# A change to a kernel

A Trainium2 kernel in Tile. Each change is traced through the code before it is run; then its result is given, and at the end why.

## The inputs

From the reference program:

~~~python
D_MODEL = 1024
BATCH = 1
SEQ = 2048
DEPTH = 1
DEC_BATCH = 8
DEC_SEQ = 4
PAST_LEN = 2048
PAGE_SIZE = 128
HEAD_DIM = 64
HEADS_PER_GROUP = 4
DIL_GROUPS = ((128, 1), (512, 4), (2048, 16))
N_DGROUPS = len(DIL_GROUPS)
ATTN_WIDTH = N_DGROUPS * HEADS_PER_GROUP * HEAD_DIM
COMB_WIDTH = HEADS_PER_GROUP * HEAD_DIM
BLOCK = 128
CHUNK = 128
SG_GROUPS = 4
SG_WIDTH = 512
SG_GROUP_DIM = SG_WIDTH // SG_GROUPS
D_FF = 4 * D_MODEL
IN_WIDTH = 3 * ATTN_WIDTH + 2 * SG_WIDTH + 2 * D_MODEL
EPS = 1e-6
NEG = -1e30
SCALE = HEAD_DIM ** -0.5
kernel_name = 'hybrid_dilated_attn_gmlp_step'
_drawn_inputs = setup_inputs
def setup_inputs(seed: int = 0) -> dict:
    key = jax.random.key(seed)
    ks = jax.random.split(key, 24)
    f32 = jnp.float32
    def nrm(k, shape, scale):
        return jax.random.normal(k, shape, f32) * scale
    def gain(k, n):
        return 1.0 + 0.05 * jax.random.normal(k, (DEPTH, n), f32)
    def cache(k, win):
        return nrm(k, (DEPTH, DEC_BATCH, min(win, PAST_LEN), 2, HEADS_PER_GROUP, HEAD_DIM), 1.0)
    return {
        'x_prompt': nrm(ks[0], (BATCH, SEQ, D_MODEL), 1.0),
        'x_sample': nrm(ks[1], (DEC_BATCH, DEC_SEQ, D_MODEL), 1.0),
        'cache_kv_w128': cache(ks[2], DIL_GROUPS[0][0]),
        'cache_kv_w512': cache(ks[3], DIL_GROUPS[1][0]),
        'cache_kv_w2048': cache(ks[4], DIL_GROUPS[2][0]),
        'norm_pre_mix': gain(ks[5], D_MODEL),
        'w_in': nrm(ks[6], (DEPTH, D_MODEL, IN_WIDTH), D_MODEL ** -0.5),
        'b_gate': nrm(ks[7], (DEPTH, 2 * D_MODEL), 0.02),
        'ln_z_g': gain(ks[8], SG_WIDTH),
        'ln_z_b': nrm(ks[9], (DEPTH, SG_WIDTH), 0.02),
        'w_spatial': nrm(ks[10], (DEPTH, SG_GROUPS, CHUNK, CHUNK), CHUNK ** -0.5),
        'b_spatial': 1.0 + nrm(ks[11], (DEPTH, SG_GROUPS, CHUNK), 0.1),
        'w_ao': nrm(ks[12], (DEPTH, COMB_WIDTH, D_MODEL), COMB_WIDTH ** -0.5),
        'w_bo': nrm(ks[13], (DEPTH, SG_WIDTH, D_MODEL), SG_WIDTH ** -0.5),
        'w_out': nrm(ks[14], (DEPTH, D_MODEL, D_MODEL), D_MODEL ** -0.5),
        'norm_post_mix': gain(ks[15], D_MODEL),
        'norm_pre_ffn': gain(ks[16], D_MODEL),
        'w_up': nrm(ks[17], (DEPTH, D_MODEL, D_FF), D_MODEL ** -0.5),
        'w_down': nrm(ks[18], (DEPTH, D_FF, D_MODEL), D_FF ** -0.5),
        'norm_post_ffn': gain(ks[19], D_MODEL),
    }
def setup_inputs(seed=0):
    import zlib
    import numpy as np
    out = dict(_drawn_inputs(seed))
    spreads = {}
    factors = {'b_gate': 8.0, 'ln_z_b': 2.879}
    for name, (base, spread) in spreads.items():
        noise = np.random.default_rng([zlib.crc32(name.encode()), seed]).standard_normal(out[name].shape)
        drawn = base * np.exp(spread * noise) if base else spread * noise
        out[name] = jnp.asarray(drawn.astype(out[name].dtype))
    for name, factor in factors.items():
        out[name] = (out[name] * factor).astype(out[name].dtype)
    return out
~~~

## The kernel

This version passes the check below. Parts that the changes do not touch are left out, as marked.

~~~python
from collections import deque
from contextlib import ExitStack, contextmanager
import numpy as np
import concourse.bass as bass
import concourse.tile as tile
from concourse import mybir
from concourse._compat import with_exitstack
F32 = mybir.dt.float32
F32R = mybir.dt.float32r
AF = mybir.ActivationFunctionType
ALU = mybir.AluOpType
AX = mybir.AxisListType.X
PSUM = bass.MemoryType.PSUM
DRAM = bass.MemoryType.DRAM
P = 128
D = 1024
SEQ = 2048
HALF = 1024
NSMP = 32
TMAX = HALF + NSMP
# ... lines 21 to 23 left out
BIG = 1.0e30
UW = 132
SPAN_T = (TMAX, HALF)
CHUNK_N = (352, 512)
KEYS = 30
SLOW = {2: (0, 1, 2), 5: (0, 1, 2)}
QUICK = {1: (0, 2), 3: (0, 1, 2), 5: (0, 2), 7: (0, 1, 2)}
KEY0 = (0, 12, 21)
# ... lines 32 to 38 stand in the diff
    ("s2", "v", ((X12, X11),)),
    ("s3", "t3", ((X21, X12),)),
    ("s1", "t1", ((X22, X21), (X12, X12))),
    ("a12", "b21", ((X11, X11),)),
    ("a22", "t4", ((X21, X21),)),
    ("s4", "b22", ((X12, X12),)),
)
SUMS = ("s1", "s2", "s3", "s4")
DIFFS = ("t1", "v", "t3", "t4")
GATE_ORDER = (
    (0, ((X12, None),)),
    (4, ((X11, X12),)),
    (2, ((X22, X12),)),
    (1, ((X22, X22), (X12, X12))),
    (5, ((X21, X22),)),
# ... lines 54 to 59 stand in the diff
    mybir.EngineType.PE, mybir.EngineType.DVE, mybir.EngineType.Activation, mybir.EngineType.Pool
)
ORDERED = ((), ENGINES, ENGINES, ENGINES[3:])
def shape_constants():
    c = np.zeros((P, C_ALL), np.float32)
    i = np.arange(P)
    c[:, C_ID : C_ID + P] = np.eye(P)
# ... lines 67 to 69 left out
    same = (q // 64) == (k // 64)
# ... lines 71 to 88 left out
def hybrid_step(ctx: ExitStack, tc: tile.TileContext, ins: dict, outs: list):
# ... lines 90 to 93 left out
    cache = [
        ins[n][0].rearrange("b i s h d -> (b i) s (h d)")
        for n in ("cache_kv_w128", "cache_kv_w512", "cache_kv_w2048")
    ]
    x_p = ins["x_prompt"][0]
    x_s = ins["x_sample"].rearrange("b t d -> (b t) d")
    yp = y_p[0]
    ys = y_s.rearrange("b t d -> (b t) d")
    w_in, w_ao, w_bo, w_out, w_up, w_down = (
        ins[n][0].rearrange("(k p) m -> p k m", p=P)
        for n in ("w_in", "w_ao", "w_bo", "w_out", "w_up", "w_down")
    )
    big = ctx.enter_context(tc.tile_pool(name="big", bufs=1))
    mp = ctx.enter_context(tc.tile_pool(name="mp", bufs=1))
    wp = ctx.enter_context(tc.tile_pool(name="wp", bufs=2))
    sm = ctx.enter_context(tc.tile_pool(name="sm", bufs=2))
    ps = ctx.enter_context(tc.tile_pool(name="ps", bufs=2, space=PSUM))
    pp = tc.tile_pool(name="pp", bufs=3, space=PSUM)
    pools, po = [pp], [pp.__enter__()]
    dr = ctx.enter_context(tc.tile_pool(name="dr", bufs=1, space=DRAM))
    act = big.tile([P, 8, 2, TMAX], F32R, name="act")
    ov = big.tile([P, 8 * TMAX], F32, name="ov")
    oa = big.tile([P, 2, 2, TMAX], F32R, name="oa")
    slots = [None] * 4
    def row(i):
        return ov[:, i * TMAX : (i + 1) * TMAX]
    def pair(j):
        return oa[:, j - 4] if j >= 4 else slots[j]
    def new_slot(j, split_pair):
        if split_pair:
            slots[j] = mp.tile([P, 2, TMAX], F32R, tag=f"slot{j}", name=f"pair{j}")
        else:
            slots[j] = mp.tile([P, 2 * TMAX], F32, tag=f"slot{j}", name=f"flat{j}")
# ... lines 127 to 146 left out
    n1_d = dr.tile([HALF, D], F32, name="n1")
    x1_d = [dr.tile([SPAN_T[s], D], F32, name=f"x1_{s}") for s in range(2)]
# ... lines 149 to 151 left out
    up_d = dr.tile([4, D // 2, 2 * D], F32, name="up_sums")
    down_d = dr.tile([4, 2 * D, D // 2], F32, name="down_sums")
    gate_d = dr.tile([4, D // 2, D], F32, name="gate_sums")
    gt_d = dr.tile([3, 4, P, 512], F32, name="gt")
# ... lines 156 to 163 left out
    def bank(kind):
        return po[0].tile([P, 512], F32, tag=kind, bufs={"g": 3, "s": 2, "u": 1}[kind], name="p" + kind)
    lanes = [deque(), deque(), deque(), deque()]
    def push(lane, gen):
        lanes[lane].append(gen)
        return gen
    @contextmanager
    def in_order(*engines):
        left = set(engines)
        with ExitStack() as held:
            for ins in reversed(list(nc.cur_bb.bb.instructions)):
                if not left:
                    break
                if ins.engine in left:
                    left.discard(ins.engine)
                    held.enter_context(tc.issue_after(ins))
            yield
    def step(lane):
        while lanes[lane]:
            try:
                with in_order(*ORDERED[lane]):
# ... lines 185 to 189 left out
    def tick(some=(0, 1, 2)):
# ... lines 191 to 202 left out
    def blocks(s, c0, n):
        out = []
        while n > 0:
            w = min(P, n)
            out.append((c0, w))
# ... lines 208 to 210 left out
    def rows_io(s, c0, n, sb, prompt, sample, store):
        k = min(n, max(0, HALF - c0))
        parts = []
        if k:
            parts.append((sb[:k], prompt[s * HALF + c0 : s * HALF + c0 + k]))
        if k < n:
            parts.append((sb[k:n], sample[c0 + k - HALF : c0 + n - HALF]))
        for a, b in parts:
# ... lines 219 to 225 left out
        raw = wp.tile([P, 8 * P], F32, tag="raw", name="raw")
# ... lines 227 to 234 left out
    def split_w(raw, o, into=None, early=False):
        if into is None:
            wh = wp.tile([P, 8 * P], F32R, tag="wh", name="wh")
            wl = wp.tile([P, 8 * P], F32R, tag="wl", name="wl")
# ... lines 239 to 246 left out
        for c in (slice(0, o // 2), slice(o // 2, o)):
            eng.tensor_tensor(wl[:, c], raw[:, c], wh[:, c].bitcast(F32), ALU.subtract)
        return wh, wl
    calls = [-3 * SUM_EVERY]
    def pace(columns):
        calls[0] += columns
        if calls[0] > SUM_EVERY:
            calls[0] -= SUM_EVERY
            step(3)
    def gemm(w, offs, rhs, n, ticks=SLOW, kind="g"):
        pace(len(offs) * n)
        pt = bank(kind)
        last = len(offs) - 1
        for i, o in enumerate(offs):
            xh, xl = rhs(i)
            for j, (a, b) in enumerate(((w[0], xh), (w[0], xl), (w[1], xh))):
                nc.tensor.matmul(
                    pt[:, :n], a[:, o : o + P], b, start=(i == 0 and j == 0), stop=(i == last and j == 2)
                )
            tick(ticks.get(i, ()))
        return pt[:, :n]
    def gemm_rows(parts, n=P):
        pt = bank("g")
        o = 0
        for terms, width in parts:
            last = len(terms) - 1
            for i, ((xh, xl), (wh, wl)) in enumerate(terms):
                for j, (a, b) in enumerate(((xh, wh), (xh, wl), (xl, wh))):
# ... lines 275 to 280 left out
    K8 = [k * P for k in range(8)]
    def act_rhs(c0, n):
        return lambda k: (act[:, k, 0, c0 : c0 + n], act[:, k, 1, c0 : c0 + n])
    def split(h, lo, src, eng):
        nc.scalar.copy(h, src)
        eng.tensor_tensor(lo, src, h.bitcast(F32), ALU.subtract)
    def rstd_of(ss, n):
        sd = sm.tile([P, 1], F32, tag="sd", bufs=4, name="sd")
        nc.scalar.activation(sd[:n], ss[:n], AF.Sqrt, bias=eps_t[:n], scale=1.0 / D)
# ... lines 290 to 292 left out
    def halves_of(xt, n, bank_of):
        for hf in range(2):
# ... lines 295 to 298 left out
            yield slice(hf * 4, hf * 4 + 4), pt.rearrange("p (k t) -> p k t", k=4)[:, :, :n]
    def bank_t():
        return ps.tile([P, 512], F32, tag="t", name="pt")
    def to_channels(xt, n, c0):
        for ks, src in halves_of(xt, n, bank_t):
            split(act[:, ks, 0, c0 : c0 + n], act[:, ks, 1, c0 : c0 + n], src, nc.vector)
            yield
    def to_h2(s, xt, n, c0):
        for ks, src in halves_of(xt, n, (lambda: bank("s")) if s == 0 else bank_t):
            st = sm.tile([P, 4, P], F32, tag="e0", name="h2")[:, :, :n]
            nc.vector.tensor_tensor(st, src, gain_ffn[:, ks].unsqueeze(2).to_broadcast([P, 4, n]), ALU.mult)
            dst = h2_d[s][ks].rearrange("k p j c -> p k j c")
            if c0 < HALF:
                nc.sync.dma_start(dst[:, :, c0 // 512, c0 % 512 : c0 % 512 + n], st)
            else:
                for j in range(2):
                    nc.sync.dma_start(dst[:, :, j, 512:], st[:, :, j * 16 : j * 16 + 16])
            yield
    def rstd_rows(x, n):
        ss = sm.tile([P, 2], F32, tag="ss2", name="ss2")
        for i in range(2):
            junk = sm.tile([P, 512], F32, tag="o4", bufs=1, name="junk")
            nc.scalar.activation(junk[:n], x[:n, i * 512 : i * 512 + 512], AF.Square, accum_out=ss[:n, i : i + 1])
        half = sm.tile([P, 1], F32, tag="sd", bufs=4, name="half")
        nc.scalar.activation(half[:n], ss[:n, 0:1], AF.Identity, bias=eps_t[:n], scale=1.0 / D)
        sd = sm.tile([P, 1], F32, tag="sd", bufs=4, name="sd")
        nc.scalar.activation(sd[:n], ss[:n, 1:2], AF.Sqrt, bias=half[:n], scale=1.0 / D)
# ... lines 326 to 328 left out
    def rstd_first(x, n):
        ss = sm.tile([P, 1], F32, tag="ss", bufs=4, name="ss")
        junk = sm.tile([P, D], F32, tag="t", bufs=1, name="junk")
# ... lines 332 to 336 left out
    def pre_mix(s, blks, gain, xts):
        for c0, n in blks:
# ... lines 339 to 344 left out
            for _ in to_channels(xts[c0], n, c0):
                pass
            yield
    def pre_mix_behind(s, gain, free):
        held = None
        for b in range(9):
            if b < 8:
                xt = sm.tile([P, D], F32, tag="x", name="xt")
# ... lines 353 to 383 left out
        ones = sm.tile([P, 512], F32, tag="e0", name="ones")[:1, :P]
# ... lines 385 to 407 left out
        raw = sm.tile([P, 4, P], F32, tag="e0", name="wsp")
# ... lines 409 to 448 left out
    def project(s, hp, g, idx, early=None):
# ... lines 450 to 506 left out
    def store_sample_rows(hp, g, smp):
# ... lines 508 to 510 left out
        st = sm.tile([NSMP, 4, P], F32, tag="e0", name="st")
        st = st[:, :3, :]
# ... lines 513 to 528 left out
    def attention(s, hp, g, idx, q, v):
        keep = (slice(7, 8), slice(1, 8, 2), slice(0, 8))[g]
        prev_at = (slice(0, 1), slice(0, 8, 2), slice(0, 8))[g]
# ... lines 532 to 536 left out
        if s == 0:
            for h in range(2):
                nc.sync.dma_start(k_keep[g][hp][:, h], units_of(slots[h][:, 1, :HALF]).bitcast(F32)[:, keep, :])
        else:
            for h in range(2):
                nc.gpsimd.dma_start(units_of(slots[h][:, 0, :HALF])[:, prev_at, :], k_keep[g][hp][:, h])
            nc.sync.dma_start(pv[:, : (1, 4, 8)[g]], v_keep[g][hp][:, 0])
# ... lines 544 to 550 left out
        if kept:
            store_units(s, g, hp, 1, kept, vt[:, keep, :])
        if s == 0:
            nc.sync.dma_start(v_keep[g][hp][:, 0], vt[:, keep, :])
# ... lines 555 to 575 left out
        def scores(u):
# ... lines 577 to 581 left out
            cs = slice(u * P, (u + 1) * P)
            for h in range(2):
                def keys(rows):
                    if not prev:
                        return slots[h][rows, 1, cs]
                    if prev[0] == "here":
                        return slots[h][rows, 1, (u - 1) * P : (u + 1) * P]
                    return slots[h][rows, :, cs]
                nc.tensor.matmul(sp[:, h, :w], qs[:, h, :], keys(slice(0, P)), start=True, stop=False)
                nc.tensor.matmul(sp[:, h, :w], qs[:, 2 + h, :], keys(slice(0, P)), start=False, stop=True)
# ... lines 592 to 600 left out
        def key_rows(units):
            st = sm.tile([P, 4, P], F32, tag="e0", name="st")[:, : len(units), :]
            for j in range(0, len(units), 2):
                two = units[j : j + 2]
                pt = ps.tile([P, 2, 2, P], F32R, tag="t", name="ptr")
                for i, u in enumerate(two):
                    for h in range(2):
                        nc.tensor.transpose(pt[:, i, h, :], slots[h][:, 1, u * P : (u + 1) * P], ident_r)
                parts = pt[:, : len(two)].bitcast(F32).rearrange("p u h (a d) -> p (u h) d a", a=2)
                nc.vector.tensor_reduce(
                    st[:, j : j + len(two), :].rearrange("p u (h d) -> p (u h) d", h=2), parts, AX, ALU.add
                )
            store_units(s, g, hp, 0, units, st)
# ... lines 614 to 624 left out
        def values(u):
            prev = prev_of(u)
            rows = [(vt if prev[0] == "here" else pv)[:, prev[1], :]] if prev else []
            rows.append(vt[:, u, :])
            tb = trans.pop(u)
            up = bank("u")[:, :P]
            for h in range(2):
                hs = slice(h * 64, h * 64 + 64)
                for e, vv in enumerate(rows):
# ... lines 634 to 658 left out
        dst = us[s][hp][:, g, :]
        if g == 0:
            nc.sync.dma_start(dst.rearrange("(u q) c -> q u c", u=8), uo)
        elif g == 1:
            d4 = dst.rearrange("(j q r) c -> q r j c", j=2, r=4)
# ... lines 664 to 666 left out
        else:
            d4 = dst.rearrange("(i u a) c -> a i u c", u=8, a=2)
            for e in range(2):
                nc.sync.dma_start(d4[e], uo[e * 64 : (e + 1) * 64])
    def merge(s, hp):
        mt = sm.tile([P, D], F32, tag="t", bufs=1, name="junk")
        def fetch(b):
            m3 = mt[:, (b % 2) * 3 * UW : (b % 2 + 1) * 3 * UW].rearrange("p (g c) -> p g c", g=3)
            nc.sync.dma_start(m3, us[s][hp][b * P : (b + 1) * P])
            return m3
        m3_next = fetch(0)
        for _ in range(6):
            yield
        for b4 in range(2):
            o4 = sm.tile([P, 512], F32, tag="o4", bufs=1, name="o4")
            for j in range(4):
# ... lines 683 to 702 left out
                o1 = o4[:, j * P : (j + 1) * P]
# ... lines 704 to 707 left out
            for _ in range(6):
                yield
            pt = ps.tile([P, 512], F32, tag="t", name="pt")
            for j in range(4):
                nc.tensor.transpose(pt[:, j * P : (j + 1) * P], o4[:, j * P : (j + 1) * P], ident)
            cs = slice(b4 * 512, b4 * 512 + 512)
            split(oa[:, hp, 0, cs], oa[:, hp, 1, cs], pt, nc.vector)
            yield
    late = {}
    def sample_attention(hp):
        if hp == 0:
            a0 = sm.tile([P, D], F32, tag="x", name="xt")
            a1 = sm.tile([P, D], F32, tag="x", name="xt")
# ... lines 721 to 726 left out
        else:
            a0 = sm.tile([P, D], F32, tag="gbc", bufs=1, name="gbc")
            q = late["t"][:, 0:512]
            U = sm.tile([P, 512], F32, tag="o4", bufs=1, name="o4")
            sc = sm.tile([P, 512], F32, tag="zs", bufs=1, name="zs")[:, :240]
            pieces = [a0[:, 0:512], a0[:, 512:1024], row(3)[:, 0:512], row(3)[:, 512:1024]]
            prods = [sm.tile([P, 512], F32, tag="e0", name="prod") for _ in range(2)]
# ... lines 734 to 737 left out
        def load_q(g):
            nc.sync.dma_start(qs[g], smp_d[g][hp][0].unsqueeze(1).to_broadcast([8, 16, 512]))
        def loads(kv):
            cs = slice(hp * P, hp * P + P)
            out = []
            for g in range(3):
                if g == 0:
                    src = cache[0][:, kv, cs].rearrange("(p i) c -> p i c", i=8)
                    for i in (0, 4):
                        out.append((g, src[:, i : i + 4, :], True, range(i, i + 4)))
                else:
                    src = cache[g][:, kv, cs].rearrange("(p i r) c -> p i r c", i=8, r=DIL[g])
                    for i in range(8):
                        out.append((g, src[:, i, :4, :], False, (KEY0[g] + i,)))
                new = smp_d[g][hp][1 + kv].unsqueeze(1).to_broadcast([8, 16, 512])
                out.append((g, new, g == 0, range(8, 12) if g == 0 else (KEY0[g] + 8,)))
            return out
        def steps(kv):
            todo, n = loads(kv), len(pieces)
            issued = 0
            for i, (g, _, shared, keys) in enumerate(todo):
                while True:
                    while issued < min(len(todo), i + n) and (hp, todo[issued][0]) in known:
                        gi, src = todo[issued][:2]
                        pc = pieces[issued % n]
                        if kv == 0 and (issued == 0 or gi != todo[issued - 1][0]):
# ... lines 764 to 769 left out
                if i == 0:
                    for _ in range(4):
                        yield None
                pc = t4(pieces[i % n])
                for j, key in enumerate(keys):
                    yield g, key, pc[:, j, :].unsqueeze(1).to_broadcast([P, 4, P]) if shared else pc
        for n, item in enumerate(steps(0)):
# ... lines 777 to 809 left out
        for item in steps(1):
# ... lines 811 to 813 left out
            n += 1
            g, key, rows = item
            pr = U if n == 0 else q if n % 2 == 0 else firsts[n // 2 % 2]
            nc.vector.tensor_tensor(
                pr.rearrange("p (t h d) -> p t h d", t=4, h=2),
                rows.rearrange("p t (h d) -> p t h d", h=2),
                sc4[:, :, :, key].unsqueeze(3).to_broadcast([P, 4, 2, 64]), ALU.mult,
            )
# ... lines 822 to 827 stand in the diff
        if n % 2:
            nc.gpsimd.tensor_tensor(U, U, pair_sum, ALU.add)
        for _ in range(5):
            yield
        pu = ps.tile([P, 512], F32, tag="t", name="pt")
        nc.tensor.matmul(pu[:8, :], b_one, U, start=True, stop=True)
        pl = bank("u")
        nc.tensor.matmul(pl[:8, :8], b_one, l, start=True, stop=True)
        rl = sm.tile([8, 8], F32, tag="sa5", bufs=1, name="rl")
        nc.vector.reciprocal(rl, pl[:8, :8])
        ot = prods[0][:8, :] if hp else sm.tile([8, 512], F32, tag="e0", name="sot")
# ... lines 839 to 846 left out
        oh, ol = (oa[:, hp, a, HALF:TMAX].rearrange("p (b t) -> p b t", t=4) for a in range(2))
        split(oh, ol, src, nc.vector)
    def sample_branch():
        smp2 = late["t"][:, 512:].rearrange("p (i m t) -> p i m t", i=2, m=8)
        tt = slice(HALF, TMAX)
        wk = []
        for k in range(2):
            t = sm.tile([P, D], F32, tag="x", name="xt")
            nc.sync.dma_start(t, w_ao[:, k])
            wk.append(t)
        yield
        o = sm.tile([P, 3, NSMP], F32, tag="smp", name="smp")[:, :2]
        nc.vector.tensor_tensor(o, oa[:, :, 0, tt].bitcast(F32), oa[:, :, 1, tt].bitcast(F32), ALU.add)
# ... lines 860 to 867 left out
        split(act[:, :, 0, tt], act[:, :, 1, tt], smp2[:, 0], nc.vector)
        yield
    def gmlp(s):
        gb = sm.tile([P, 2, 512], F32, tag="gbc", bufs=1, name="lnb")
        nc.sync.dma_start(gb[:, 0, :], ins["ln_z_g"].to_broadcast([P, 512]))
        nc.sync.dma_start(gb[:, 1, :], ins["ln_z_b"].to_broadcast([P, 512]))
        zt = ov[:, 4 * TMAX : 4 * TMAX + 4096].rearrange("p (b c) -> p b c", b=8)
        zs = sm.tile([NSMP, 512], F32, tag="zs", bufs=1, name="zs") if s == 0 else None
        def token_major(m, st):
            cs = slice(m * P, (m + 1) * P)
            yield
            for hf in range(2):
                pt = ps.tile([P, 512], F32, tag="t", name="pt")
                for j in range(4):
                    b = hf * 4 + j
                    nc.tensor.transpose(pt[:, j * P : (j + 1) * P], st[:, b * P : (b + 1) * P], ident)
# ... lines 884 to 887 left out
            if s == 0:
                pt = ps.tile([P, 512], F32, tag="t", name="pt")
                nc.tensor.transpose(pt[:NSMP, :P], st[:, HALF:TMAX], ident)
                nc.scalar.activation(zs[:, cs], pt[:NSMP, :P], AF.Gelu)
        def layer_norm():
            groups = [(zt[:, b, :], P) for b in range(8)] + ([(zs, NSMP)] if s == 0 else [])
            mv = sm.tile([P, 9, 2], F32, tag="mv", bufs=1, name="mv")
            nc.vector.memset(mv, 1.0)
            for i, (z, n) in enumerate(groups):
# ... lines 897 to 905 left out
            for i, (z, n) in enumerate(groups):
# ... lines 907 to 909 left out
            if s == 0:
                nc.sync.dma_start(sg_s[0].rearrange("b t c -> (b t) c"), zs)
        def gate(g):
            cs = slice(g * P, (g + 1) * P)
            new_slot(g, True)
            yield
            for hf in range(3 if s == 0 else 2):
# ... lines 917 to 925 left out
                else:
                    n = NSMP
                    nc.tensor.matmul(pt[:, :n], zs[:, cs], w_bd[:, g, :], start=True, stop=True)
                    bias = b_sp[:, g, :4].unsqueeze(1).to_broadcast([P, 8, 4])
                    v3 = lambda ap: ap.rearrange("p (b t) -> p b t", b=8)
                tmp = sm.tile([P, 512], F32, tag="e0", name="gtmp")
                nc.vector.tensor_tensor(v3(tmp[:, :n]), v3(pt[:, :n]), bias, ALU.add)
                ts = slice(hf * 512, hf * 512 + n)
                z1 = row(g)[:, ts]
                nc.gpsimd.tensor_tensor(z1, z1, tmp[:, :n], ALU.mult)
                split(pair(g)[:, 0, ts], pair(g)[:, 1, ts], z1, nc.vector)
                yield
        moved = []
        for m in range(4):
            w = load_w([w_in[:, :, 2816 + m * P : 2816 + (m + 1) * P]])
            st = slots[2][:, (m % 2) * TMAX : (m % 2 + 1) * TMAX]
            if m >= 2:
                drain(0, moved[m - 2])
            for c0, n in chunks(s):
                pt = gemm(w, K8, act_rhs(c0, n), n, QUICK)
                copy_any(st[:, c0 : c0 + n], pt)
            moved.append(push(0, token_major(m, st)))
        push(0, layer_norm())
        for n_done, m in enumerate((0, 3, 1, 2)):
            if n_done == 2:
                drain(2)
            w = load_w([w_in[:, :, 2304 + m * P : 2304 + (m + 1) * P]])
            for c0, n in chunks(s):
                pt = gemm(w, K8, act_rhs(c0, n), n, QUICK)
                nc.scalar.activation(row(m)[:, c0 : c0 + n], pt, AF.Gelu)
            push(2 if n_done == 3 else 0, gate(m))
    def parts_of_four(*tiles):
        out = []
        for t in tiles:
# ... lines 960 to 963 left out
    def mix_seven():
        order = [4, 5, 6, 7, 0, 1, 2, 3]
        lo, hi = slice(0, 512), slice(512, HALF)
        halves = (lo, hi)
        def forms():
            for k in range(4):
                u = sm.tile([P, D], F32, tag="t", bufs=1, name="junk")
                l = sm.tile([P, D], F32, tag="gbc", bufs=1, name="gbc")
                for x, i in ((u, k), (l, k + 4)):
                    nc.vector.tensor_tensor(
                        x, act[:, i, 0, :HALF].bitcast(F32), act[:, i, 1, :HALF].bitcast(F32), ALU.add
                    )
                    yield
                t1, v, t3, t4 = differ(u[:, lo], u[:, hi], l[:, lo], l[:, hi], u[:, lo], l[:, hi], l[:, lo])
# ... lines 978 to 985 stand in the diff
                ws = [load_w([w_in[:, :, o : o + P]]) for o in (3328, 4352)]
                g0 = [sm.tile([P, TMAX], F32, tag="x", name="xt") for _ in range(2)]
                for i in range(2):
                    for c0, n in chunks(1):
                        pt = gemm(ws[i], K8, act_rhs(c0, n), n)
                        nc.scalar.activation(
                            g0[i][:, c0 : c0 + n], pt, AF.Sigmoid, bias=b_gate[:, i * 8 : i * 8 + 1]
                        )
                for lane in range(3):
                    drain(lane)
                push(1, forms())
            else:
                st = sm.tile([P, TMAX], F32, tag="x", name="xt")
# ... lines 999 to 1005 stand in the diff
                    copy_any(out[:, h], pa)
                pb = gemm(wo, K8[2:6], lambda k: (pair(k)[:, 0, h], pair(k)[:, 1, h]), 512)
                if m == 0:
                    nc.vector.tensor_tensor(g0[1][:, h], g0[1][:, h], pb, ALU.mult)
                    nc.gpsimd.tensor_tensor(out[:, h], g0[0][:, h], g0[1][:, h], ALU.add)
                else:
                    copy_any(st[:, h], pb)
            if m:
                nc.sync.dma_start(pb_d[m], st[:, :HALF])
        drain(1)
# ... lines 1016 to 1030 stand in the diff
        ops.update(zip(("v", "t4", "t1"), places))
        def gate_form(form, m):
            if form in SUMS:
                src = gate_d[SUMS.index(form), :, m * P : (m + 1) * P]
            else:
                i, j = int(form[1]) - 1, int(form[2]) - 1
                c = 3328 + i * D + m * P
                src = ins["w_in"][0][j * 512 : j * 512 + 512, c : c + P]
            return src.rearrange("(k p) m -> p k m", p=P)
# ... lines 1040 to 1046 stand in the diff
                blocks_of[m] = [
                    sm.tile([P, TMAX], F32, tag="x", name="xt") if m % 2
                    else sm.tile([P, D], F32, tag=tag, bufs=1, name="gx")
                    for tag in ("t", "gbc")
                ]
            a, b = blocks_of[m]
            X = {X11: a[:, lo], X12: a[:, hi], X21: b[:, lo], X22: b[:, hi]}
            w, x = next(ws), ops[SEVEN[p][1]]
            pace(4 * 512)
            pt = bank("g")
            for k in range(4):
                for j, (c, d) in enumerate(((0, 0), (0, 1), (1, 0))):
# ... lines 1059 to 1071 left out
            if i in (4, 6):
                h = halves[i == 6]
                pb = sm.tile([P, 512], F32, tag="e0", name="pbx")
# ... lines 1075 to 1078 left out
            if m == 7:
                for ks, h, upto in ((range(8), lo, 1), (range(4), hi, 2), (range(4, 8), hi, 5)):
                    for k in ks:
                        if (k < 7 and i == upto) or (k == 7 and i == (4 if h is lo else 6)):
                            split(act[:, k, 0, h], act[:, k, 1, h], row(order[k])[:, h], nc.vector)
    def mix(s):
        order = [4, 5, 6, 7, 0, 1, 2, 3]
        if s == 0:
            late["t"] = sm.tile([P, D], F32, tag="t", bufs=1, name="junk")
            smp2 = late["t"][:, 512:].rearrange("p (i m t) -> p i m t", i=2, m=8)
        for m in range(8):
            cs = slice(m * P, (m + 1) * P)
            wa = load_w([w_in[:, :, 3328 + m * P : 3328 + (m + 1) * P]])
            wb = load_w([w_in[:, :, 4352 + m * P : 4352 + (m + 1) * P]])
            ga, gb = (sm.tile([P, TMAX], F32, tag="x", name="xt") for _ in range(2))
            for i, (w, gt) in enumerate(((wa, ga), (wb, gb))):
                for c0, n in chunks(s):
                    pt = gemm(w, K8, act_rhs(c0, n), n)
                    nc.scalar.activation(
                        gt[:, c0 : c0 + n], pt, AF.Sigmoid, bias=b_gate[:, i * 8 + m : i * 8 + m + 1]
# ... lines 1099 to 1104 left out
            wo = load_w([w_ao[:, :, cs], w_bo[:, :, cs]])
            for c0, n in chunks(s):
                na = min(n, HALF - c0)
                aa, bb = slice(c0, c0 + na), slice(c0, c0 + n)
                pa = gemm(wo, K8[:2], lambda k: (oa[:, k, 0, aa], oa[:, k, 1, aa]), na, kind="s")
                nc.vector.tensor_tensor(ga[:, aa], ga[:, aa], pa, ALU.mult)
                pb = gemm(wo, K8[2:6], lambda k: (pair(k)[:, 0, bb], pair(k)[:, 1, bb]), n)
                nc.vector.tensor_tensor(gb[:, bb], gb[:, bb], pb, ALU.mult)
                nc.gpsimd.tensor_tensor(row(order[m])[:, aa], ga[:, aa], gb[:, aa], ALU.add)
            if s == 0:
                for i, gt in enumerate((ga, gb)):
                    nc.scalar.copy(smp2[:, i, m, :], gt[:, HALF:])
        for c0, n in chunks(s):
            cc = slice(c0, min(c0 + n, HALF))
            for m in range(8):
                split(act[:, m, 0, cc], act[:, m, 1, cc], row(order[m])[:, cc], nc.vector)
        if s == 0:
            push(2, sample_branch())
    def sum_squares(yt, off, n, t):
        ss = sm.tile([P, 2], F32, tag="ss2", name="ss2")
        pts = []
        for hf in range(2):
# ... lines 1127 to 1132 left out
            pts.append(pt)
# ... lines 1134 to 1136 left out
    def out_rows(s, behind=None):
# ... lines 1138 to 1143 left out
        rows = ov[:, : 8 * D].rearrange("p (b c) -> p b c", b=8)
        n_rows = 9 if s == 0 else 8
        def of(b):
            return (slots[3][:NSMP, :D], NSMP) if b == 8 else (rows[:, b, :], P)
        def parts_of(tiles, kn, width):
            out = []
            for wh, wl in tiles:
                for i in range(kn):
                    out.append((wh[:, i * width : (i + 1) * width], wl[:, i * width : (i + 1) * width]))
            return out
        paces = [0]
        def norms(b):
            for _ in norm_steps(b):
                paces[0] += 1
                yield
        def norm_steps(b):
            y, n = of(b)
            if s == 0:
                xt = slots[3][:, D : 2 * D]
            else:
                xt = sm.tile([P, D], F32, tag="x", name="xt")
# ... lines 1165 to 1177 left out
        def moved():
            for b in range(n_rows):
                y, n = of(b)
                if s == 1:
                    y = sm.tile([P, D], F32, tag="x", name="xt")
                    nc.sync.dma_start(y, n1_d[b * P : (b + 1) * P])
                    for _ in range(8):
                        yield
                for _ in range(3):
# ... lines 1187 to 1190 left out
                for _ in to_h2(s, y, n, b * P):
                    yield
                    yield
        def lhs(b):
            cs = slice(b * P, b * P + of(b)[1])
            return [(act[:, k, 0, cs], act[:, k, 1, cs]) for k in range(8)]
        pa = parts_of([load_w([w_out[:, k : k + 4, 0:256]]) for k in (0, 4)], 4, 256)
        pb = parts_of([load_w([w_out[:, 4 * i : 4 * i + 4, 256:512]], oa[:, i]) for i in range(2)], 4, 256)
        pc = [load_w([w_out[:, 2 * i : 2 * i + 2, 512:1024]], slots[i]) for i in range(2)]
        for b in range(0, 8, 2):
            pt = gemm_rows([(list(zip(lhs(c), pa)), 256) for c in (b, b + 1)])
            copy_any(rows[:, b : b + 2, :256], pt.rearrange("p (b c) -> p b c", b=2))
        if s == 0:
            drain(2)
            pt = gemm_rows([(list(zip(lhs(8), pa)), 256)], NSMP)
            copy_any(of(8)[0][:, :256], pt)
        pc += [load_w([w_out[:, k : k + 2, 512:1024]], slots[2] if k == 4 else None) for k in (4, 6)]
# ... lines 1208 to 1212 left out
        for b in range(n_rows):
# ... lines 1214 to 1222 left out
            elif b == 0:
# ... lines 1224 to 1226 left out
            return [moved(), differences(s)]
        push(1, differences(s))
        return free
    def weight_sums():
        def parts(a11, a12, a21, a22, dst):
            s1, s2, s3, s4 = dst
            return ((s1, a21, a22), (s3, a11, a21), (s2, a11, s1), (s4, a12, s2))
# ... lines 1234 to 1250 stand in the diff
                if n < len(todo):
                    with tc.issue_after(load[0].ins):
                        nc.sync.dma_start(todo[n][i][0], todo[n][i][1])
                    yield
                j = n - (2 if i == 3 else 1)
                if 0 <= j < len(todo):
                    nc.gpsimd.dma_start(todo[j][i][0], todo[j][i][2], accum_op=ALU.add, max_dma_last_dim=8192)
                    yield
    def differences(s):
        n = HALF_T[s]
        for k in range(4):
            u, l = (sm.tile([P, 2, TMAX // 2], F32, tag="x", name="xt")[:, :, :n] for _ in range(2))
            nc.sync.dma_start(u, h2_d[s][k])
            nc.sync.dma_start(l, h2_d[s][k + 4])
            for _ in range(8):
                yield
            for i, out in enumerate(differ(u[:, 0, :], u[:, 1, :], l[:, 0, :], l[:, 1, :], u[:, 0, :], l[:, 1, :], l[:, 0, :])):
# ... lines 1268 to 1280 left out
    def up_form(form, f):
        if form in SUMS:
            src = up_d[SUMS.index(form), :, f * P : (f + 1) * P]
        else:
            i, j = int(form[1]) - 1, int(form[2]) - 1
            src = ins["w_up"][0][j * 512 : j * 512 + 512, i * 2048 + f * P : i * 2048 + (f + 1) * P]
        return src.rearrange("(k p) m -> p k m", p=P)
    def down_form(form, k, nk, m, nm):
        if form in SUMS:
            src = down_d[SUMS.index(form), k * P : (k + nk) * P, m : m + nm]
        else:
            i, j = int(form[1]) - 1, int(form[2]) - 1
            src = ins["w_down"][0][j * 2048 + k * P : j * 2048 + (k + nk) * P, i * 512 + m : i * 512 + m + nm]
# ... lines 1294 to 1297 left out
    def weight_stream(srcs):
        for i in range(0, len(srcs), 2):
            two = srcs[i : i + 2]
            raw, _ = fetch_w(two)
            for j, src in enumerate(two):
                nk = src.shape[1]
                t = wp.tile([P, 2, 512], F32R, tag=("wh", "wl")[j], name="wf")
                in_parts(t[:, 0], t[:, 1], raw[:, j * 512 : (j + 1) * 512], nc.gpsimd)
                yield t.rearrange("p a (k m) -> p a k m", k=nk)
    def ffn():
        two = TMAX // 2
        slot_pairs = {}
        def place(name):
            if name == "oa":
                return [oa.rearrange("p i a t -> p (i a t)").rearrange("p (k a t) -> p k a t", k=4, a=2)]
            if name[0] == "s":
                if name not in slot_pairs:
                    j = int(name[1])
                    for i in range(j, j + 2):
                        new_slot(i, True)
                    slot_pairs[name] = [
                        slots[i].rearrange("p a t -> p (a t)").rearrange("p (k a t) -> p k a t", k=2, a=2)
                        for i in range(j, j + 2)
                    ]
                return slot_pairs[name]
            i, j = int(name[1]), int(name[2])
            return [act[:, 4 * i : 4 * i + 4, :, j * two : (j + 1) * two]]
        stages = [None, 0]
        def stage(n):
            if stages[0] is None:
                t = sm.tile([P, TMAX], F32, tag="x", name="xt")
            else:
                stages[1] = (stages[1] + 1) % len(stages[0])
                j, i = stages[0][stages[1]]
                t = slots[j][:, i * TMAX : (i + 1) * TMAX]
            return t[:, : 2 * n].rearrange("p (k c) -> p k c", k=2)
# ... lines 1334 to 1338 left out
        def fill(name, n, src):
            k = 0
            out = []
            for part in place(name):
                for i in range(0, part.shape[1], 2):
                    v = part[:, i : i + 2, :, :n]
                    raw = stage(n)
# ... lines 1346 to 1362 left out
        def mults(s, pt, w, x, first, last):
            for j, (a, b) in enumerate(((0, 0), (0, 1), (1, 0))):
# ... lines 1365 to 1374 left out
        def up(s, ops):
# ... lines 1376 to 1382 left out
            for u, p in order:
                _, b, uses = SEVEN[p]
# ... lines 1385 to 1407 left out
        def down(s, ring, X, aside):
            n = HALF_T[s]
            ws = weight_stream(
                [down_form(a, k, 2, m * P, 2 * P) for a, _, _ in SEVEN for m in (0, 2) for k in range(0, 16, 2)]
            )
            for p, (a, b, uses) in enumerate(SEVEN):
# ... lines 1414 to 1418 left out
                for m in (0, 2):
                    pts = [product_bank(s) for _ in range(2)]
# ... lines 1421 to 1429 left out
        def down_rows(s, ring, y, gain):
            n = HALF_T[s]
            srcs = [down_form(a, k, 1, 0, 512) for a, _, _ in SEVEN for k in range(16)]
            ws = weight_stream(srcs[:-4])
            def tail_weights():
                for i in range(2):
                    raw, _ = fetch_w(srcs[2 * i - 4 :][:2])
                    flat = slots[i].rearrange("p a t -> p (a t)")
                    for j in range(2):
                        t = flat[:, j * 1024 : j * 1024 + 1024].rearrange("p (a k m) -> p a k m", a=2, k=1)
                        in_parts(t[:, 0, 0], t[:, 1, 0], raw[:, j * 512 : (j + 1) * 512], nc.vector)
                        tail.append(t)
# ... lines 1442 to 1445 left out
            for p, (a, b, uses) in enumerate(SEVEN):
# ... lines 1447 to 1452 left out
                outs = [(t, slice(0, 512)) for t in range(4)]
                if last:
                    outs[3:] = [(3, slice(0, 256)), (3, slice(256, 512))]
                pts = [product_bank(s) for _ in outs]
                def rows(k, i, w):
                    t, cs = outs[i]
                    for j, (c, d) in enumerate(((0, 0), (0, 1), (1, 0))):
# ... lines 1460 to 1463 left out
                if last:
                    for t in range(4):
                        push(0, finish_rows(t, y[:, t, :], gain))
                    xs = [residual_rows(4 + t, stage(512)) for t in range(4)]
# ... lines 1468 to 1484 left out
                for i, (t, cs) in enumerate(outs):
# ... lines 1486 to 1492 left out
        def add_mean(b, ss):
# ... lines 1494 to 1497 left out
            nc.scalar.activation(m, ss, AF.Identity, bias=means.get(b, eps_t), scale=1.0 / D)
            means[b] = m
        def lower_half(b, y, gain):
            ss = sm.tile([P, 1], F32, tag="ss", bufs=4, name="ss")
            junk = sm.tile([P, D], F32, tag="t", bufs=1, name="junk")
# ... lines 1503 to 1507 left out
        def finish_upper(b, pt, y, gain, xt, cs):
            nc.vector.tensor_tensor(y[:, cs], y[:, cs], pt[:, cs], ALU.add)
            ss = sm.tile([P, 1], F32, tag="rs", bufs=4, name="ss")
            junk = sm.tile([P, D], F32, tag="t", bufs=1, name="junk")
# ... lines 1512 to 1518 left out
            nc.scalar.activation(sd[:, 0:1], ss, AF.Sqrt, bias=means[b], scale=1.0 / D)
            nc.vector.reciprocal(sd[:, 1:2], sd[:, 0:1])
            for hf in (1, 0):
                cols = slice(hf * 512, hf * 512 + 512)
                nc.vector.scalar_tensor_tensor(xt[:, hf], y[:, cols], sd[:, 1:2], xt[:, hf], ALU.mult, ALU.add)
                nc.sync.dma_start(yp[HALF + b * P : HALF + (b + 1) * P, cols], xt[:, hf])
        def finish_rows(b, y, gain):
            xt = sm.tile([P, TMAX], F32, tag="x", name="xt")[:, :D]
            nc.sync.dma_start(xt, x1_d[1][b * P : (b + 1) * P])
            ss = sm.tile([P, 1], F32, tag="ss", bufs=4, name="ss")
            junk = sm.tile([P, D], F32, tag="t", bufs=1, name="junk")
# ... lines 1530 to 1537 left out
        ring0 = ("oa", "a00", "a10", "s0")
        ring1 = ("a01", "a11", "oa", "a00")
        acc = ov.rearrange("p (j m t) -> p j m t", j=2, m=8)
        forms = [b for _, b, _ in SEVEN]
# ... lines 1542 to 1612 left out
        for hp in range(2):
# ... lines 1614 to 1654 left out
def kernel(**inputs):
# ... lines 1656 to 1661 left out
    arrays, ins, outs = {}, {}, []
    named = {name: _np.ascontiguousarray(inputs[name]) for name in _INS}
    named["shape_constants"] = shape_constants()
    for name, a in named.items():
        arrays[f"in_{name}_dram"] = a
        ins[name] = nc.dram_tensor(
            f"in_{name}_dram", a.shape, _mybir.dt.from_np(a.dtype), kind="ExternalInput"
        ).ap()
    for i, (shape, dtype) in enumerate(_OUTS):
        dt = _mybir.dt.from_np(_np.dtype(dtype))
        outs.append(nc.dram_tensor(f"out_{i}_dram", shape, dt, kind="ExternalOutput").ap())
# ... lines 1673 to 1676 left out
~~~

## The check

Each version is built for the chip and then run in the instruction-level simulator with its race detector on. The run must end, and the outputs must be finite and agree with the reference within bounds. A version can fail by a data race, a semaphore race, a deadlock, NaN or inf, wrong values, a read of memory that it has not written, or a refusal by the build. The simulator fills memory that was never written with NaN and refuses most reads of bytes that still belong to an earlier tile. Tile gives a tile its slot at its first write; tiles of one tag take their slots in the order in which the code first writes them, while other ready work may be reordered; a deadlock over slots is found when the kernel is built. The race detector takes semaphore waits and drains, with what follows from them, as order. Queue order serves between TensorE's matmuls and transposes, except in the row-tile case below; on another engine it does not order a compute instruction's write after an earlier compute instruction's read, whatever the distance. It also counts as data races, when nothing orders them, two engines on one PSUM bank and 32-partition quadrant, reads included; two matmuls from different row tiles of one tiling mode into one bank and quadrant; and two Pool instructions in which different Q7 cores both read or both write the same 16 partitions, the cores being counted from each operand's start partition. A wait on an engine's compute instruction covers its earlier compute instructions. Most reads of SBUF or PSUM bytes last written under another tensor's name are refused, padding included.

## Change 1, to the kernel above

~~~diff
--- before.py
+++ after.py
@@ -32,7 +32,7 @@
 LAG_T, LAG_V = 2, 1
 C_ID, C_STD, C_RES, C_ONE, C_BD, C_REP, C_SMP = 0, 128, 384, 640, 648, 680, 712
 C_ALL = 832
-SUM_EVERY = 8500
+SUM_EVERY = 4250
 X11, X12, X21, X22 = range(4)
 SEVEN = (
     ("a11", "b11", ((X11, None),)),
@@ -54,6 +54,7 @@
     (6, ((X12, X12),)),
     (3, ((X22, X22), (X12, X12))),
 )
+PLACED = {1: (0, (0, 1, 2, 3)), 4: (1, (0, 1)), 5: (1, (2, 3)), 8: (2, (0, 1)), 9: (2, (2, 3))}
 FORMS = ("b11", "b21", "b22") + DIFFS
 HALF_T = (TMAX // 2, HALF // 2)
 ENGINES = (
@@ -822,6 +823,8 @@
             if n % 2:
                 pair_sum = pr
                 yield
+                if hp == 0:
+                    yield
             elif n:
                 nc.vector.tensor_tensor(pair_sum, pair_sum, pr, ALU.add)
                 nc.gpsimd.tensor_tensor(U, U, pair_sum, ALU.add)
@@ -978,8 +981,21 @@
                 split(act[:, k, 0, hi], act[:, k, 1, hi], t3, nc.vector)
                 for i, x in enumerate((v, t4, t1)):
                     nc.sync.dma_start(gt_d[i, k], x)
-                for _ in range(3):
+                for _ in range(4):
                     yield
+            staged.append(stage(0))
+            yield
+        staged = []
+        def stage(i):
+            out = []
+            for k, tag in enumerate(("e0", "e0", "zs", "o4")):
+                out.append(sm.tile([P, 512], F32, tag=tag, bufs=2 if tag == "e0" else 1, name="gt"))
+                nc.sync.dma_start(out[k], gt_d[i, k])
+            return out
+        def place(i, ks):
+            with in_order(*ENGINES):
+                for k in ks:
+                    split(places[i][k][:, 0], places[i][k][:, 1], staged[i][k], nc.vector)
         for m in range(8):
             cs = slice(m * P, (m + 1) * P)
             if m == 0:
@@ -999,7 +1015,7 @@
             wo = load_w([w_ao[:, :, cs], w_bo[:, :, cs]])
             out = row(order[m])
             for h in halves:
-                pa = gemm(wo, K8[:2], lambda k: (oa[:, k, 0, h], oa[:, k, 1, h]), 512, kind="s")
+                pa = gemm(wo, K8[:2], lambda k: (oa[:, k, 0, h], oa[:, k, 1, h]), 512, {1: (1,)}, "s")
                 if m == 0:
                     nc.vector.tensor_tensor(g0[0][:, h], g0[0][:, h], pa, ALU.mult)
                 else:
@@ -1016,15 +1032,8 @@
         places = []
         for j in range(4):
             new_slot(j, True)
-        for i, tiles in enumerate(((slots[0], slots[1]), (slots[2], slots[3]), (oa,))):
+        for tiles in ((slots[0], slots[1]), (slots[2], slots[3]), (oa,)):
             places.append(parts_of_four(*tiles))
-            for k, x in enumerate(places[i]):
-                if k < 2:
-                    st = sm.tile([P, 512], F32, tag="e0", name="gt")
-                else:
-                    st = sm.tile([P, 512], F32, tag=("zs", "o4")[k - 2], bufs=1, name="gt")
-                nc.sync.dma_start(st, gt_d[i, k])
-                split(x[:, 0], x[:, 1], st, nc.vector)
         def quarter(i, j):
             return [act[:, 4 * i + k, :, halves[j]] for k in range(4)]
         ops = {"b11": quarter(0, 0), "b21": quarter(1, 0), "b22": quarter(1, 1), "t3": quarter(0, 1)}
@@ -1040,7 +1049,11 @@
         seq = [(m, i) for i in range(7) for m in (1, 2)] + [(m, i) for m in range(3, 8) for i in range(7)]
         ws = weight_stream([gate_form(SEVEN[GATE_ORDER[i][0]][0], m) for m, i in seq])
         blocks_of = {}
-        for m, i in seq:
+        for n, (m, i) in enumerate(seq):
+            if n in PLACED:
+                place(*PLACED[n])
+            if n in (2, 6):
+                staged.append(stage(len(staged)))
             p, uses = GATE_ORDER[i]
             out = row(order[m])
             if i == 0:
@@ -1234,17 +1247,17 @@
         def by_rows(name, dst):
             w = ins[name][0]
             hk, hm = w.shape[0] // 2, w.shape[1] // 2
-            n = hk // 4
-            for q in range(4):
+            n = hk // 8
+            for q in range(8):
                 u, l = slice(q * n, (q + 1) * n), slice(hk + q * n, hk + (q + 1) * n)
                 todo.append(parts(w[u, :hm], w[l, :hm], w[u, hm:], w[l, hm:], [dst[i, u] for i in range(4)]))
         todo = []
         by_rows("w_up", up_d)
-        for q in range(2):
-            w = ins["w_in"][0]
-            ca, cb = (slice(o + q * 512, o + q * 512 + 512) for o in (3328, 4352))
-            dst = [gate_d[i, :, q * 512 : q * 512 + 512] for i in range(4)]
-            todo.append(parts(w[:512, ca], w[512:, ca], w[:512, cb], w[512:, cb], dst))
+        w = ins["w_in"][0]
+        ca, cb = (slice(o, o + D) for o in (3328, 4352))
+        for q in range(4):
+            u, l = slice(q * P, (q + 1) * P), slice(512 + q * P, 512 + (q + 1) * P)
+            todo.append(parts(w[u, ca], w[l, ca], w[u, cb], w[l, cb], [gate_d[i, u] for i in range(4)]))
         by_rows("w_down", down_d)
         for n in range(len(todo) + 2):
             for i in range(4):
~~~

### Trace

1. Hunks in diff order.
 - `SUM_EVERY` goes from 8500 to 4250. It paces lane 3 and seeds `calls`.
 - `PLACED` is a new table keyed by loop trip `n`.
 - `sample_attention` gains one `yield` per odd product when `hp == 0`.
 - `forms()` yields four times per `k` instead of three, then calls `stage(0)`. New `staged`, `stage` and `place` use tags `e0`, `zs`, `o4` and DRAM `gt_d`.
 - The `pa` gemm takes `{1: (1,)}` as ticks and `"s"` as bank kind.
 - The block that loaded `gt_d` and split it into `places` is removed.
 - The `seq` loop calls `place` and `stage` by trip number.
 - `weight_sums` is cut into 8 + 4 + 8 pieces, the gate pieces by rows.

2. Pacing. Could the gate sums now be emitted too late, so that `gate_form` reads unwritten `gate_d`? The old `todo` has 4+2+4 items and the new one 8+4+8. Each trip before the last two gives 4 yields for loads and up to 4 for accumulates: n=0 gives 4, n=1 gives 7, later ones 8. The last old gate item is 5, done by n=7: 4+7+6·8 = 59 steps. The last new gate item is 11, done by n=13: 4+7+12·8 = 107 steps. Columns needed are about 59·8500 + 25500 = 527000 before and 107·4250 + 12750 = 467500 after, so the new sums come earlier. The whole list takes 80 old steps (about 705500 columns) and 160 new ones (about 692750), again earlier.

3. `pace` steps at most once per call. Could a call add more than 4250 columns, so that steps are lost? The largest printed call is 8·512 = 4096, and `pace(4 * 512)` adds 2048. Both are below 4250, so no backlog grows. Where lane 3 is pushed is left out; the 60000-column margin over the old schedule covers about 14 steps lost to an empty lane.

4. Piece shapes. `w_up`: hk=512, n=64, eight slices reach 512, and `dst[i, u]` is [64, 2048]. `w_down`: hk=2048, n=256, eight slices reach 2048, width 512. Gate: `u` = 0..127 up to 384..511, `l` = 512..639 up to 896..1023, `ca` = 3328..4351, `cb` = 4352..5375, destination [128, 1024] in `gate_d` [4, 512, 1024]. Every row and column is covered once, and the argument order equals that of `by_rows`.
 The sum s2 adds s1: at one n, the i=0 accumulate for item n-1 is traced before the i=2 accumulate for the same item; s4 uses n-2. The Trainium skill says an accumulating DMA needs the earlier DMA's semaphore; these are tracked accesses to `dr` tiles, so Tile emits that wait.

5. Extra `yield` for `hp == 0`. Does the slower generator keep `x` tiles into another user's first write? In `gmlp` the printed tags are `gbc`, `zs`, `e0` and `mv`, and `drain(2)` stands at `n_done == 2`, before `mix` takes `x`. The lane it is pushed on is left out, so this closes only on the printed lines.

6. `forms()` and its end. `stage` and `staged` are closure names bound before the m loop; `forms()` is pushed at m == 0 and runs later, so both exist. `stage(0)` reads `gt_d[0, k]` for k=0..3, all stored earlier in the same generator, in a tracked DRAM tile. Yields are 4·(2+4)+1 = 25. Ticks for lane 1 are one in `pa` and one in `pb`, for 2 halves and 8 m: 32. The `drain(1)` after the loop guarantees the end anyway, so `staged` has length 1 there.

7. The new `pa` tick. `offs` has two entries, so i=1 is the last; `tick((1,))` runs after the last matmul and before the copy. `forms()` allocates no PSUM, so bank kind `s` is not competed for. It writes `act`, but from m ≥ 1 the gemms read `oa` and `pair(k)` only, and the m == 0 gate gemms are traced before the push. No collision.

8. Slots of the staged tiles. `stage(0)` holds both `e0` slots, `zs` and `o4`. Who else first-writes these tags before their last read? Lanes 0 to 2 were drained before `forms()` was pushed; the m loop writes `x`, `t` and `gbc`; n=0 has i=0 and makes no `pbx`. At n=1 `place(0, all)` reads all four.
 At n=2 `stage(1)` follows. At n=4 `place(1, (0, 1))` and at n=5 `place(1, (2, 3))` read it. At n=6 `stage(2)` follows. At n=8 and n=9 the third set is read.

9. Trip n=8 is (m=1, i=4), which also writes `pbx` under `e0`. Would that first write wait on a tile read later? `place(2, (0, 1))` stands at the top of the trip and reads both `e0` tiles before `pbx`. What remains for n=9 is `zs` and `o4`, which `pbx` does not use. n=9 makes the second `pbx`, whose slot is free too. No cycle.

10. Operands against use. `seq` starts with i=0..6 for m=1,2, so i=3 is n=6,7; i=4 is n=8,9; i=6 is n=12,13. `GATE_ORDER[3]` is SEVEN 1 (`v`), [4] is SEVEN 5 (`t4`), [6] is SEVEN 3 (`t1`). Placement ends at n=1, 5 and 9, before n=6, 8 and 12. The earlier products use `b11`, `b21` and `t3`, all in `act`. `zip(("v", "t4", "t1"), places)` agrees with the store order `(v, t4, t1)`.

11. Targets of the late writes. `new_slot` makes tiles that take their place at the first split, after the last traced `pair(k)` read. `oa` is rewritten at n=8; its last readers are the `pa` matmuls, traced earlier, so Tile orders the write after them. `split` runs a ScalarE copy and a VectorE subtract on SBUF with the removed block's dtypes.

12. `place` under `in_order(*ENGINES)`. Its edges point only to instructions already traced on the same engine. The staging DMAs wait on earlier splits, and the splits on earlier DMAs, so all edges run backward in trace order and form no loop.

13. Weighing. No step reached a fault. The riskiest access is the `e0` reuse at n=8, closed by `place(*PLACED[n])` standing ahead of the `pbx` tile; next is `gate_d` timing, closed by the count in step 2. The forecast is that the version passes, with residual doubt from the left-out lane pushes.

Verdict before the run: it passes the check (chance of passing: 83 in 100).

### Result

The version passed the check. It also gave the right result on a Trainium2 chip.

## Why change 1 passed

A near version deadlocked:

~~~text
DeadlockException: Deadlock detected!
Tile flat3_14409 (needed by I-14410, InstDMACopy from kernel.py::1360) is waiting for a slot of tag 'slot3' of pool 'mp' (bufs=1); all of that tag's slots are held by pair3_12673.
Tile pbx_12886 (needed by I-12887, InstDMACopy from kernel.py::1089) is waiting for a slot of tag 'e0' of pool 'sm' (bufs=2); all of that tag's slots are held by gt_12839, gt_12841.
Tile wf_13072 (needed by I-13073, InstTensorCopy from kernel.py::1310) is waiting for a slot of tag 'wl' of pool 'wp' (bufs=2); all of that tag's slots are held by wf_12987, wf_13034.
[cut]
~~~

From that version to this one:

~~~diff
--- before.py
+++ after.py
@@ -55,4 +55,5 @@
     (3, ((X22, X22), (X12, X12))),
 )
+PLACED = {1: (0, (0, 1, 2, 3)), 4: (1, (0, 1)), 5: (1, (2, 3)), 8: (2, (0, 1)), 9: (2, (2, 3))}
 FORMS = ("b11", "b21", "b22") + DIFFS
 HALF_T = (TMAX // 2, HALF // 2)
@@ -1050,10 +1051,8 @@
         blocks_of = {}
         for n, (m, i) in enumerate(seq):
-            if n in (1, 5, 9):
-                place(n // 4, (0, 1))
-            elif n in (2, 6, 10):
-                place(n // 4, (2, 3))
-            elif n in (3, 7):
-                staged.append(stage(n // 4 + 1))
+            if n in PLACED:
+                place(*PLACED[n])
+            if n in (2, 6):
+                staged.append(stage(len(staged)))
             p, uses = GATE_ORDER[i]
             out = row(order[m])
~~~

The weakest place is tag `e0`, two slots. `stage(2)` fills both at n=6, and trip n=8, (m=1, i=4), is the first to make `pbx` under the same tag. `8: (2, (0, 1))` makes `place` read both `e0` tiles at the top of that trip, before `pbx` is traced. The `zs` and `o4` tiles stay until n=9, but `pbx` does not use those tags.

The near version called `stage(2)` at n=7 but `place(2, (0, 1))` only at n=9. Its message names that pair: `pbx_12886` waits for `e0`, held by `gt_12839, gt_12841`. Those slots are released only by the n=9 splits, and `with in_order(*ENGINES):` puts these behind the last instruction already traced on each engine. Instructions of trip n=8 that consume `pbx` likely sit among those; their lines are left out. If so, that closes the cycle. The `wf` and `flat3` waits are likely downstream.

The deciding rule comes from the code and the message: a slot is freed only after its tile's last access, here a read by the n=9 splits, and `in_order` holds that reader behind earlier-traced work. Nothing of the near version reached a chip.

The trace in hindsight. Step 9 decided it: it asked whether `pbx` waits on a tile read later, and closed that with the n=8 `place`.

Step 5 is false in "the printed tags are `gbc`, `zs`, `e0` and `mv`": `gmlp` also takes `t` of `ps` and the slot tags through `new_slot`. Nothing rests on it.

Step 1 is false in "`forms()` yields four times per `k` instead of three": only the closing loop goes from three to four, and with the two yields after the sums the total goes from five to six per `k`, which step 6 counts rightly.

Step 12 is incomplete rather than false. Its backward `in_order` edges exist in the near version too, which deadlocked: there the slot wait pointed forward, from n=8 to n=9. Only step 9 covers that.

Steps 2, 3 and 5 rest on left-out lane pushes, step 7 on the unseen `differ`. The counts (59, 107, 25, 32) recount correctly. The pass settles these doubts for the checked run; the right chip result agrees.

To carry over. When staged tiles share a tag with tiles a loop makes, and their readers are pinned behind earlier-traced work by `in_order`, find the first trip that makes a competing tile and check that the staged tiles' last reads are traced before it.
